# A change to a kernel

A Trainium2 kernel in Tile. Each change is traced through the code before it is run; then its result is given, and at the end why.

## The inputs

From the reference program:

~~~python
D_MODEL = 1024
BATCH = 1
SEQ = 2048
DEPTH = 1
GRID_W = 64
CTX_LEN = 256
MIX_WIDTH = D_MODEL
RG_WIDTH = MIX_WIDTH // 2
RG_BLOCKS = 8
RG_BLOCK = RG_WIDTH // RG_BLOCKS
RG_C = 8.0
CONV_W = 4
CONV_PAD_L = (CONV_W - 1) // 2
CONV_PAD_R = CONV_W - 1 - CONV_PAD_L
HG_WIDTH = MIX_WIDTH - RG_WIDTH
HG_HEAD = 128
HG_HEADS = HG_WIDTH // HG_HEAD
HG_CHUNK = 64
IN_SIZES = (RG_WIDTH, RG_WIDTH, HG_WIDTH, HG_WIDTH, HG_WIDTH, HG_WIDTH, HG_WIDTH)
N_IN = sum(IN_SIZES)
N_GROUPS = 4
EXPERTS_PER_GROUP = 8
N_EXPERTS = N_GROUPS * EXPERTS_PER_GROUP
TOP_K = 2
D_EXPERT = D_MODEL // 2
MOE_BLOCK = 256
ALPHA = (2.0 * DEPTH) ** 0.25
BETA = (8.0 * DEPTH) ** -0.25
LN_EPS = 1e-6
kernel_name = "hymba_rglru_hgrn2_hmoe_deepnorm_prefix"
~~~

## The kernel

This version passes the check below. Parts that the changes do not touch are left out, as marked.

~~~python
from contextlib import ExitStack
import concourse.bass as bass
import concourse.tile as tile
from concourse import mybir
from concourse._compat import with_exitstack
from concourse.masks import make_identity
F32 = mybir.dt.float32
F32R = mybir.dt.float32r
I32 = mybir.dt.int32
U8 = mybir.dt.uint8
U32 = mybir.dt.uint32
AF = mybir.ActivationFunctionType
ALU = mybir.AluOpType
AX = mybir.AxisListType
PSUM = bass.MemoryType.PSUM
DRAM = bass.MemoryType.DRAM
D = 1024
L = 2048
LC = 256
W = 768
PASSES = ((256, 0), (0, 512), (0, 1280))
SPILL = 1280
KC = 8
NTILE = L // 128
ALPHA = 2.0 ** 0.25
EPS = 1e-6
FAR = -3.0e38
# ... lines 28 to 37 stand in the diff
MODS = (4, 8, 4)
TURNS = """
    300fale 000lfae 500aelf 600leaf 100lfae 400alfe 200fale 101lefa 200alfe 220ealf 311ealf 311fale 310flae
    510aelf 610lefa 111lfae 500alfe 111fale 411lefa 210alfe 210ealf 311ealf 311fale 310flae 510aefl 610lefa
    111lfae 500alfe 211fale 412lefa 200alfe 210ealf 311ealf 311fale 310flae 510aelf 610lefa 102lfae 500lfae
# ... lines 43 to 53 left out
def cut(ap, off, dims):
    return bass.AP(tensor=ap.tensor, offset=ap.offset + off, ap=[list(ap.ap[0])] + [[s, n] for s, n in dims])
def rev(ap):
    (s, n) = ap.ap[-1]
    return bass.AP(tensor=ap.tensor, offset=ap.offset + s * (n - 1), ap=[list(ap.ap[0]), [-s, n]])
@with_exitstack
def hymba_kernel(ctx, tc, xT, ctxT, x, small, rows, ada_w, w_in, gate_w, w_out, router_w, w1, w3, w2, out):
    nc = tc.nc
    dve, act, pe, pool, sp = nc.vector, nc.scalar, nc.tensor, nc.gpsimd, nc.sync
    dram = ctx.enter_context(tc.tile_pool(name="dram", bufs=1, space=DRAM))
    modD = dram.tile([1, 4096], F32, name="modD")
    oD = dram.tile([L, 512], F32, name="oD")
    hgD = dram.tile([512, L], F32, name="hgD")
    rgD = dram.tile([512, L], F32, name="rgD")
    qbD = dram.tile([4, 128, SPILL], F32, name="qbD")
    ubD = dram.tile([4, 128, SPILL], F32, name="ubD")
    sbD = dram.tile([4, 128, SPILL], F32, name="sbD")
# ... lines 71 to 77 stand in the diff
    big = ctx.enter_context(ExitStack())
    upool = early.enter_context(tc.tile_pool(name="upool", bufs=1))
    fk = early.enter_context(tc.tile_pool(name="fk", bufs=1))
    hgp = big.enter_context(tc.tile_pool(name="hgp", bufs=1))
    tmp = big.enter_context(tc.tile_pool(name="tmp", bufs=2))
    ca = big.enter_context(tc.tile_pool(name="ca", bufs=1))
    ident = const.tile([128, 128], F32, name="ident")
    make_identity(nc, ident)
    sm = ca.tile([128, 108], F32, name="sm")
    sp.dma_start(sm, small)
# ... lines 88 to 95 left out
    psT = ctx.enter_context(tc.tile_pool(name="psT", bufs=2, space=PSUM))
    psP = early.enter_context(tc.tile_pool(name="psP", bufs=3, space=PSUM))
    psA = early.enter_context(tc.tile_pool(name="psA", bufs=2, space=PSUM))
    psO = early.enter_context(tc.tile_pool(name="psO", bufs=1, space=PSUM))
    start = ctx.enter_context(ExitStack())
    start.enter_context(tc.manual_schedule())
# ... lines 102 to 136 left out
    def level_masks():
        mi = hgp.tile([128, 128], I32, name="mi", tag="km", bufs=3)
        mj = hgp.tile([128, 128], I32, name="mj", tag="km", bufs=3)
        pool.iota(mi, pattern=[[0, 128]], base=0, channel_multiplier=1)
        pool.iota(mj, pattern=[[1, 128]], base=0, channel_multiplier=0)
# ... lines 142 to 144 left out
        for lv in range(7):
            lo, hi = float(1 << lv), float(2 << lv)
            dve.tensor_scalar(mf, mi, lo, None, op0=ALU.is_ge)
            dve.tensor_scalar(mg, mi, hi, None, op0=ALU.is_lt)
            dve.tensor_tensor(masks[:, lv, :], mf, mg, op=ALU.mult)
    ones = const.tile([128, 128], F32, name="ones")
    pool.memset(ones, 1.0)
    tri = const.tile([128, 128], F32, name="tri")
    pool.memset(tri, 1.0)
    pool.affine_select(out=tri, in_=tri, pattern=[[1, 128]], compare_op=ALU.is_gt, fill=0.0, base=0, channel_multiplier=-1)
    iota = const.tile([128, 32], F32, name="iota")
    pool.iota(iota, pattern=[[1, 32]], base=0, channel_multiplier=0, allow_small_or_imprecise_dtypes=True)
    ecol = const.tile([32, 1], F32, name="ecol")
    pool.iota(ecol, pattern=[[0, 1]], base=0, channel_multiplier=1, allow_small_or_imprecise_dtypes=True)
# ... lines 159 to 167 stand in the diff
    pool.memset(nhalf, -0.5)
    dest = const.tile([128, NTILE, 2], I32, name="dest")
    base = const.tile([128, 32], F32, name="base")
    lead_e = const.tile([1, 1], I32, name="lead_e")
    lead_ix = const.tile([128, 2], I32, name="lead_ix")
    etab = const.tile([1, 32], I32, name="etab")
# ... lines 174 to 191 stand in the diff
    sh1, sc1 = ([ca.tile([128, 4, 2], F32, name=n + "ab"[i]) for i in range(2)] for n in ("sh", "sc"))
    def unit_fetch(c0):
        raw = upool.tile([128, KC, 128], F32, name="wr", tag="wr", bufs=NWR)
        sp.dma_start(raw, w_in[c0 // 128])
        return raw
    def unit_split(raw):
        hi = upool.tile([128, KC, 128], F32R, name="wh", tag="wh", bufs=2)
        lo = upool.tile([128, KC, 128], F32R, name="wl", tag="wl", bufs=2)
        split(hi, lo, raw)
        return hi, lo
    def split(hi, lo, raw, eng=dve):
        act.copy(hi, raw)
        eng.tensor_sub(lo, raw, hi.bitcast(F32))
# ... lines 205 to 209 left out
    def fetch_u(p, bi, k, n, pl, tag, bufs):
        q0, x0 = PASSES[p]
        b0, bn = BLOCKS[p][bi]
        src = xT[:, x0 + b0 - q0:x0 + b0 - q0 + bn] if b0 >= q0 else ctxT[:, b0:b0 + bn]
        t = pl.tile([128, n, bn], F32, name="ur", tag=tag, bufs=bufs)
        sp.dma_start(t, src[128 * k:128 * k + 128 * n, :].rearrange("(k p) t -> p k t", p=128))
# ... lines 216 to 218 left out
    places = iter(("F", "K", "wr") * 16)
# ... lines 220 to 237 left out
        for kk in range(2):
# ... lines 239 to 289 left out
        (wh, wl), (uh, ul) = w, u
        ps = psP.tile([128, 512], F32, name="pp", tag="pp")[:, :n]
# ... lines 292 to 298 left out
    def mods():
        for g in range(8):
            acc = tmp.tile([128, 512], F32, name="macc", tag="macc", bufs=1)
            for k in range(KC):
                raw = tmp.tile([128, 512], F32, name="mraw", tag="mraw", bufs=1)
# ... lines 304 to 321 left out
    class Head:
        def __init__(self, h, p):
            self.h, self.p = h, p
            self.F = fk.tile([128, 2, W], F32, name="F", tag="F", bufs=2)
            self.K = fk.tile([128, 2, W], F32, name="K", tag="K", bufs=2)
# ... lines 327 to 348 left out
                pt = psT.tile([128, 4, 128], F32, name="pt", tag="pt")
# ... lines 350 to 359 left out
        def run(self):
# ... lines 361 to 367 left out
            k0 = hgp.tile([128, T], F32, name="k0", tag="km", bufs=3)
# ... lines 369 to 378 left out
            for lv in range(7):
                b = 1 << lv
                nb = T // b
# ... lines 382 to 398 left out
                F = F2
# ... lines 400 to 423 left out
            def chain(d, U, order):
                dve.tensor_copy(S0[d], S[:, h, d, :])
                st, cur = {}, S0[d]
# ... lines 427 to 476 left out
    class Lru:
        def __init__(self, t, p):
            self.t, self.p = t, p
        def conv(self, ps, b0, bn):
            t = self.t
            if b0 == 0:
# ... lines 483 to 485 left out
                self.st = tmp.tile([128, 4, W], F32, name="rgs", tag="rgs", bufs=1)
            xc = self.xc[:, b0:b0 + bn]
            row = 64 if b0 >= PASSES[self.p][0] else bn
# ... lines 489 to 505 left out
        def steps(self):
            t, st, rr = self.t, self.st, self.rr
# ... lines 508 to 527 left out
            if self.p == 2:
                n1 = W - PASSES[1][0]
# ... lines 530 to 548 left out
        def close(self):
            t, p, st = self.t, self.p, self.st
# ... lines 551 to 554 left out
            n1, n0 = (W - PASSES[pp][0] for pp in (1, 0))
# ... lines 556 to 563 left out
    slots = []
    def add(p, c0, blocks, evac, then=None):
# ... lines 566 to 568 left out
    def plan(i, p):
# ... lines 570 to 586 left out
        def finish():
            todo.append(lambda: lru().gelu())
            todo.append(lambda: lru().close())
# ... lines 590 to 600 left out
    for p in range(3):
        parts = [plan(i, p) for i in range(4)]
# ... lines 603 to 610 left out
    for si in range(len(slots), 3, -1):
        a, b, c, d = slots[si - 4:si]
        turn = si == len(slots) or slots[si][0] != d[0] or (si - 4 > 0 and slots[si - 5][0] != a[0])
        if turn and [x[2] for x in (a, b, c, d)] == [0, 1, 0, 1]:
            slots[si - 4:si] = [a, c, b, d]
    units = []
    for sl in slots:
        if sl[:2] not in units:
            units.append(sl[:2])
    uses = [units.index(sl[:2]) for sl in slots]
    last_use = {n: si for si, n in enumerate(uses)}
    last_block = {}
    for si, sl in enumerate(slots):
# ... lines 624 to 631 left out
    def wo_fetch(m):
        while len(wraw) < min(m, KC):
            j = len(wraw)
            if j in (4, 5):
                wraw.append(upool.tile([128, D], F32, name="wr", tag="wr", bufs=2))
            else:
                wraw.append(fk.tile([128, D], F32, name="wor", tag="FK"[j % 2], bufs=2))
# ... lines 639 to 648 left out
    def project():
        raws, ws = [raw0], [w0]
        fill = []
        state = dict(scan=None)
# ... lines 653 to 677 left out
        for _ in build_u(0, 0, u00):
            pass
        for _ in build_u(0, 1, u01):
# ... lines 681 to 732 left out
        for _ in mod:
# ... lines 734 to 750 left out
    with ExitStack() as st:
        fc = st.enter_context(tc.tile_pool(name="fc", bufs=1))
        fp = st.enter_context(tc.tile_pool(name="fp", bufs=2))
        fs = st.enter_context(tc.tile_pool(name="fs", bufs=2))
        st.enter_context(tc.manual_schedule())
        fk4 = [fk.tile([128, 2 * W], F32, name=n, tag=t, bufs=2) for n, t in (("g1", "F"), ("l1g", "K"), ("l1b", "F"), ("l2g", "K"))]
        g1, l1g, l1b, l2g = (t[:, :D] for t in fk4)
        l2b = fc.tile([128, D], F32, name="l2b")
# ... lines 759 to 770 left out
        M, Y, U, E = {}, {}, {}, {}
        scattered = []
        spacer = fc.tile([1, 1], F32, name="spacer")
        def loads(i):
            r0 = 128 * i
# ... lines 776 to 832 left out
            ps = psP.tile([128, 512], F32, name="py", tag="pp")
# ... lines 834 to 842 left out
            dve.tensor_mul(r[:, s], d["ps"], g1[:, s])
# ... lines 844 to 862 left out
        def stores(i):
            r0 = 128 * i
# ... lines 865 to 880 left out
        def top2(i):
# ... lines 882 to 891 left out
            ee = fs.tile([128, 2], F32, name="ee")
# ... lines 893 to 914 left out
            dve.tensor_copy(ee, ei[:, 0:2])
            yield
            dve.tensor_tensor(ho, iota[:, None, :].to_broadcast([128, 2, 32]), ee[:, :, None].to_broadcast([128, 2, 32]), op=ALU.is_equal)
            yield
            dve.tensor_add(both, ho[:, 0, :], ho[:, 1, :])
            E[i] = ee, ho, both
            yield "weights"
            dve.tensor_scalar(c[:, 5:6], c[:, 4:5], 1.0, c[:, 2:3], op0=ALU.add, op1=ALU.mult)
# ... lines 923 to 926 left out
        def count(i):
            ee, ho, both = E.pop(i)
            pc = psA.tile([128, 2, 32], F32, name="pc", tag="pa")
            pe.matmul(pc[:, 0, :], tri, both, start=True, stop=True)
            pe.matmul(pc[:, 1, :], ones, both, start=True, stop=True)
            E[i] = ee, ho, pc
        def place(i):
            ee, ho, pc = E.pop(i)
            pos = fs.tile([128, 32], F32, name="pos")
            dve.tensor_add(pos, pc[:, 0, :], base)
            dve.tensor_add(base, base, pc[:, 1, :])
# ... lines 938 to 944 stand in the diff
                                        in_=tok[:, i, k, :], in_offset=None)
                for other in scattered:
                    tc.declare_no_dep(sc.ins, other.ins, reason="every slot is one token's")
                scattered.append(sc)
        lead = fs.tile([128, 32], F32, name="lead", bufs=1)
        def choose():
            most = fs.tile([128, 8], F32, name="gm")
            which = fs.tile([128, 8], U32, name="gi")
            c = fs.tile([128, 8], F32, name="c")
            dve.max(most, base)
            dve.max_index(which, most, base)
            dve.tensor_copy(lead_e, which[0:1, 0:1])
            dve.tensor_copy(c[:, 0:1], which[:, 0:1])
# ... lines 958 to 964 stand in the diff
        def turn_lead(X):
            pts = []
            for k0 in (0, 4):
                pt = psT.tile([128, 4, 128], F32, name="ptx", tag="pt")
                for k in range(4):
                    pe.transpose(pt[:, k, :], X[:, 128 * (k0 + k):128 * (k0 + k) + 128], ident)
                pts.append(pt)
            return pts
        def ranks():
            key, cmp, oh = (fs.tile([32, 32], F32, name=n, bufs=1) for n in ("key", "cmp", "oh"))
            kcol = fs.tile([32, 1], F32, name="kcol", bufs=1)
            dve.scalar_tensor_tensor(key, base[:32], 32.0, iota[:32], op0=ALU.mult, op1=ALU.subtract)
            dve.scalar_tensor_tensor(key, lead[:32], float(1 << 20), key, op0=ALU.mult, op1=ALU.add)
            dve.tensor_mul(cmp, key, ident[:32, :32])
            dve.tensor_reduce(kcol, cmp, axis=AX.X, op=ALU.add)
            dve.tensor_scalar(cmp, key, kcol, None, op0=ALU.is_gt)
            dve.tensor_reduce(rank, cmp, axis=AX.X, op=ALU.add)
            dve.tensor_scalar(oh, iota[:32], rank, None, op0=ALU.is_equal)
            pt = psA.tile([128, 64], F32, name="ptt", tag="pa")
            pe.matmul(pt[0:1, :32], ecol, oh, start=True, stop=True)
# ... lines 985 to 987 left out
        at = lambda j, f: f(order[j]) if 0 <= j < NTILE else None
        for j in range(-3, NTILE + 4):
# ... lines 990 to 1032 left out
            else:
                for k in range(KC):
# ... lines 1035 to 1042 left out
    early.close()
    tb = ctx.enter_context(tc.tile_pool(name="tb", bufs=1))
    otab = tb.tile([1, 2, NOV + 2], I32, name="otab")
    tabs = tb.tile([32, 6, 32], F32, name="tabs")
    tcol = tb.tile([32, 8], F32, name="tcol")
# ... lines 1048 to 1054 stand in the diff
        dve.tensor_mul(col, base[:32], ident[:32, :32])
        dve.tensor_reduce(ccol, col, axis=AX.X, op=ALU.add)
        yield
        pt = psT.tile([128, 512], F32, name="ptt", tag="pt")
# ... lines 1059 to 1068 stand in the diff
        pe.matmul(pt[:32, 0:1], ident[:32, :32], ov, start=False, stop=True)
        dve.tensor_copy(oend, pt[:32, 0:1])
        dve.tensor_scalar(le, iota[:32], oend, None, op0=ALU.is_ge)
        yield
# ... lines 1073 to 1080 stand in the diff
        pe.matmul(pt[0:1, 0:32], erank, eq, start=True, stop=True)
        pe.matmul(pt[0:1, 32:64], n1, eq, start=True, stop=False)
        pe.matmul(pt[0:1, 32:64], n2, le, start=False, stop=True)
        pe.matmul(pt[0:1, 64:65], ones[:32, 0:1], ov, start=True, stop=True)
        pool.memset(otab, 0)
        dve.tensor_copy(otab[0:1, 0, :NOV], pt[0:1, :NOV])
        dve.tensor_add(otab[0:1, 1, :NOV], pt[0:1, 32:32 + NOV], j128[0:1, :NOV])
# ... lines 1088 to 1094 stand in the diff
        psY = st.enter_context(tc.tile_pool(name="psY", bufs=2, space=PSUM))
        er = st.enter_context(tc.tile_pool(name="er", bufs=NRAW))
        eu = st.enter_context(tc.tile_pool(name="eu", bufs=NUP))
        ed = st.enter_context(tc.tile_pool(name="ed", bufs=NDOWN))
        ex = st.enter_context(tc.tile_pool(name="ex", bufs=2))
        eg = st.enter_context(tc.tile_pool(name="eg", bufs=1))
        g2 = rows_to(eg, "g2", 3 * D, src=modD)
        def piece_src(e, n):
            if n < 8:
                kp = n // 2
                src = (w1, w3)[n % 2][bass.ds(e, 1), 256 * kp:256 * kp + 256, :]
                return src.rearrange("o (k p) f -> p (o k) f", p=128)
            return w2[bass.ds(e, 1), 128 * (n - 8):128 * (n - 8) + 128, :].rearrange("o p (k f) -> p (o k) f", k=2)
        def fetch(e, n, q=sp):
            raw = er.tile([128, 2, 512], F32, name="raw", tag="raw")
            q.dma_start(raw, piece_src(e, n))
            return raw
        def split(raw, n):
            pl = eu if n < 8 else ed
            hi = pl.tile([128, 2, 512], F32R, name="whi", tag="whi")
            lo = pl.tile([128, 2, 512], F32R, name="wlo", tag="wlo")
# ... lines 1116 to 1145 stand in the diff
                for kk in range(2):
# ... lines 1147 to 1187 stand in the diff
                sched.append(many.pop(0))
            if one:
                sched.append(one.pop())
        weights = [{} for _ in range(32)]
# ... lines 1192 to 1210 stand in the diff
            while state["fetch"] < min(m, len(pieces)):
                s_, n = pieces[state["fetch"]]
                raws[s_, n] = fetch(reg(s_), n, q)
                state["fetch"] += 1
        def pump(m):
            while m and state["split"] < len(pieces):
                s_, n = pieces[state["split"]]
                if (n < 8 and 8 * s_ + n - NUP >= state["up"]) or (n >= 8 and 4 * s_ + n - 8 - NDOWN >= state["down"]):
                    return
                weights[s_][n] = split(raws.pop((s_, n)), n)
                state["split"] += 1
                fetch_to(state["split"] + NRAW)
                m -= 1
        if True:
            B = []
# ... lines 1226 to 1276 stand in the diff
        ENG = (mybir.EngineType.SP,)
        nov = nc.values_load(otab[0:1, 0, NOV:NOV + 1], min_val=0, max_val=NOV)
        with tc.For_i(0, nov) as i:
            oe = ex.tile([1, 2], I32, name="oe", tag="oe")
# ... lines 1281 to 1291 stand in the diff
                b.up(kp)
            b.hidden()
            b.turn_hidden()
# ... lines 1295 to 1311 stand in the diff
            if i in ASTAT:
                sq = gp.tile([128, D], F32, name="sq2", bufs=1)
                act.activation(sq, f[i], AF.Identity, scale=-1.0 / D, accum_out=mv[i][:, 0:1])
                act.activation(sq, f[i], AF.Square, bias=mv[i][:, 0:1], accum_out=mv[i][:, 1:2])
            else:
                bs = gs.tile([128, 2, 6], F32, name="bs2")
                for nh in range(2):
                    dve.bn_stats(bs[:, nh, :], f[i][:, 512 * nh:512 * nh + 512])
                dve.bn_aggr(mv[i], bs)
        def scale2(i):
            rs[i] = rstd_of(gs, mv[i][:, 1:2], 1, 1.0 / D if i in ASTAT else 1.0)
        def norm2(i):
# ... lines 1324 to 1330 stand in the diff
                pool.tensor_add(f[i], f[i], l2b)
            sp.dma_start(out[128 * i:128 * i + 128, :], f[i])
        steps = (stats2, scale2, norm2, affine2)
        lag = (0, LAG, LAG + 1, LAG + 2)
        for i in range(NTILE + lag[-1]):
# ... lines 1336 to 1338 left out
def lay(i):
# ... lines 1340 to 1344 left out
    cc = np.stack([i["c"][0], i["c_ctx"]], -1).reshape(KC, 128, 2).transpose(1, 0, 2).reshape(128, 16)
# ... lines 1346 to 1350 left out
    rows = np.concatenate([i["ada_b"][0, 2048:], i["ln1_g"][0], i["ln1_b"][0], i["ln2_g"][0], i["ln2_b"][0],
                           i["router_g_b"][0], i["router_e_b"][0]])[None]
    gw = i["rg_gate_w"][0].reshape(4, 4, 2, 64, 64).transpose(2, 3, 0, 1, 4).reshape(2, 64, 16, 64)
    w_in = i["w_in"][0].reshape(KC, 128, 28, 128).transpose(2, 1, 0, 3)
# ... lines 1355 to 1359 left out
def kernel(**inputs):
# ... lines 1361 to 1366 left out
    for name in _INS:
        a = np.ascontiguousarray(laid[name])
        arrays[f"in_{name}_dram"] = a
        args.append(nc.dram_tensor(f"in_{name}_dram", a.shape, mybir.dt.from_np(a.dtype), kind="ExternalInput").ap())
    args.append(nc.dram_tensor("out_0_dram", (L, D), F32, kind="ExternalOutput").ap())
# ... lines 1372 to 1375 left out
~~~

## The check

Each version is built for the chip and then run in the instruction-level simulator with its race detector on. The run must end, and the outputs must be finite and agree with the reference within bounds. A version can fail by a data race, a semaphore race, a deadlock, NaN or inf, wrong values, a read of memory that it has not written, or a refusal by the build. The simulator fills memory that was never written with NaN and refuses most reads of bytes that still belong to an earlier tile. Tile gives a tile its slot at its first write; tiles of one tag take their slots in the order in which the code first writes them, while other ready work may be reordered; a deadlock over slots is found when the kernel is built.

## Change 1, to the kernel above

~~~diff
--- before.py
+++ after.py
@@ -28,10 +28,10 @@
 ASTAT = ()
 DADD = (13, 14, 15)
 LAG = 1
-NFIX = [3] + [2] * 13 + [1] * 18
-NSB = sum(NFIX)
+ROWS = [288] + [224] * 4 + [176] * 3 + [160] * 2 + [144] * 4 + [128] * 6 + [112] * 2 + [96] + [80] * 9
 NOV = 30
-NRAW, NUP, NDOWN = 10, 9, 4
+LE = L + 128
+NRAW, NUP, NDOWN = 9, 9, 4
 NWR, NUR = 2, 4
 SPOOL = (1,)
 EXTRA = (-9, -8, -2, -1)
@@ -71,7 +71,7 @@
     rsD = dram.tile([4, 2, 128, 4, W], F32, name="rsD")
     u2D = dram.tile([L + 128, D], F32, name="u2D")
     accD = dram.tile([L + 128, D], F32, name="accD")
-    idxD = dram.tile([32 * L, 2], I32, name="idxD")
+    idxD = dram.tile([32 * LE, 2], I32, name="idxD")
     otD = dram.tile([1, 2 * (NOV + 2)], I32, name="otD")
     const = ctx.enter_context(tc.tile_pool(name="const", bufs=1))
     early = ctx.enter_context(ExitStack())
@@ -159,9 +159,11 @@
     nfix = const.tile([32, 1], F32, name="nfix")
     nmore = const.tile([32, 1], F32, name="nmore")
     pool.memset(nfix, 0.0)
-    for v in range(max(NFIX)):
-        pool.tensor_scalar(nmore, ecol, float(sum(n > v for n in NFIX)), None, op0=ALU.is_lt)
+    below = 0
+    for v in sorted(set(ROWS)):
+        pool.tensor_scalar(nmore, ecol, float(sum(n >= v for n in ROWS)), float(v - below), op0=ALU.is_lt, op1=ALU.mult)
         pool.tensor_add(nfix, nfix, nmore)
+        below = v
     tok = const.tile([128, NTILE, 2, 2], I32, name="tok")
     pool.iota(tok.rearrange("p i k o -> p i (k o)"), pattern=[[128, NTILE], [0, 4]], base=0, channel_multiplier=1)
     nhalf = const.tile([128, 4], F32, name="nhalf")
@@ -174,18 +176,19 @@
     rank = const.tile([32, 1], F32, name="rank")
     pool.memset(base, 0.0)
     blank = tmp.tile([128, 512], I32, name="blank", tag="macc", bufs=1)
-    zi = blank[:, 0:256].rearrange("p (r o) -> p r o", o=2)
+    zi = blank[:, 0:272].rearrange("p (r o) -> p r o", o=2)
     pool.memset(zi, 0)
-    pool.iota(zi[:, :, 0], pattern=[[1, 128]], base=L, channel_multiplier=0)
-    zero = blank[:, 256:512].bitcast(F32)
+    pool.iota(zi[:, 0:128, 0], pattern=[[1, 128]], base=L, channel_multiplier=0)
+    pool.iota(zi[:, 128:136, 0], pattern=[[1, 8]], base=L, channel_multiplier=0)
+    zero = blank[:, 272:400].bitcast(F32)
     pool.memset(zero, 0.0)
     def init_tables():
-        rows0 = zero[:, None, :].to_broadcast([128, 4, 256])
+        rows0 = zero[:, None, :].to_broadcast([128, 8, 128])
         for a in range(4):
             pool.dma_start(idxD.rearrange("(p a r) o -> a p (r o)", p=128, a=4)[a], zi.rearrange("p r o -> p (r o)"))
             if a < 3:
                 t, r0 = ((u2D, L), (accD, L), (u2D, 0))[a]
-                pool.dma_start(t[r0:r0 + 128, :].rearrange("p (n c) -> p n c", n=4), rows0)
+                pool.dma_start(t[r0:r0 + 128, :].rearrange("p (n c) -> p n c", n=8), rows0)
             yield
     gw = ca.tile([128, 16, 128], F32, name="gw")
     pool.memset(gw, 0.0)
@@ -938,7 +941,7 @@
             dve.tensor_tensor(ho, ho, pos[:, None, :].to_broadcast([128, 2, 32]), op=ALU.mult)
             sl = fs.tile([128, 2], F32, name="sl")
             dve.tensor_reduce(sl, ho, axis=AX.X, op=ALU.add)
-            dve.scalar_tensor_tensor(dest[:, i, :], ee, float(L), sl, op0=ALU.mult, op1=ALU.add)
+            dve.scalar_tensor_tensor(dest[:, i, :], ee, float(LE), sl, op0=ALU.mult, op1=ALU.add)
             for k in range(2):
                 pool.memset(spacer, 0.0)
                 sc = pool.indirect_dma_start(out=idxD, out_offset=bass.IndirectOffsetOnAxis(ap=dest[:, i, k:k + 1], axis=0),
@@ -958,7 +961,7 @@
             dve.tensor_scalar(lead, iota, c[:, 0:1], None, op0=ALU.is_equal)
             dve.scalar_tensor_tensor(base, lead, 128.0, base, op0=ALU.mult, op1=ALU.max)
             e = nc.values_load(lead_e[0:1, 0:1], engines=(mybir.EngineType.SP,), min_val=0, max_val=31)
-            sp.dma_start(lead_ix, idxD[bass.ds(e * L, 128), :])
+            sp.dma_start(lead_ix, idxD[bass.ds(e * LE, 128), :])
             X = upool.tile([128, D], F32, name="X0", tag="wr", bufs=2)
             pool.indirect_dma_start(out=X, out_offset=None, in_=u2D, in_offset=bass.IndirectOffsetOnAxis(ap=lead_ix[:, 0:1], axis=0))
             return e, X
@@ -1048,7 +1051,7 @@
     start2 = ctx.enter_context(ExitStack())
     start2.enter_context(tc.manual_schedule())
     oh, col, cge, le, eq, j128 = (tabs[:, n, :] for n in range(6))
-    ccol, erank, cnt, nb_, ov, oend, n1, n2 = (tcol[:, n:n + 1] for n in range(8))
+    ccol, erank, cnt, ov, oend, n1, n2 = (tcol[:, n:n + 1] for n in range(7))
     def overflow():
         dve.tensor_scalar(j128, iota[:32], 128.0, None, op0=ALU.mult)
         dve.tensor_scalar(oh, iota[:32], rank, None, op0=ALU.is_equal)
@@ -1059,10 +1062,9 @@
         pe.matmul(pt[:32, 0:1], oh, ecol, start=True, stop=True)
         pe.matmul(pt[:32, 1:2], oh, ccol, start=True, stop=True)
         dve.tensor_copy(erank, pt[:32, 0:1])
-        dve.tensor_copy(cnt, pt[:32, 1:2])
+        dve.tensor_scalar(cnt, pt[:32, 1:2], nfix, None, op0=ALU.subtract)
         dve.tensor_scalar(cge[:, :16], j128[:, :16], cnt, None, op0=ALU.is_lt)
-        dve.tensor_reduce(nb_, cge[:, :16], axis=AX.X, op=ALU.add)
-        dve.tensor_scalar(ov, nb_, nfix, 0.0, op0=ALU.subtract, op1=ALU.max)
+        dve.tensor_reduce(ov, cge[:, :16], axis=AX.X, op=ALU.add)
         yield
         pt = psT.tile([128, 512], F32, name="ptt", tag="pt")
         pe.matmul(pt[:32, 0:1], tri[:32, :32], ov, start=True, stop=False)
@@ -1073,8 +1075,7 @@
         pt = psT.tile([128, 512], F32, name="ptt", tag="pt")
         pe.matmul(pt[:32, :32], ones[:32, :32], le, start=True, stop=True)
         dve.tensor_scalar(eq, pt[:32, :32], ecol, None, op0=ALU.is_equal)
-        dve.tensor_scalar(n1, nfix, 128.0, None, op0=ALU.mult)
-        dve.scalar_tensor_tensor(n1, erank, float(L), n1, op0=ALU.mult, op1=ALU.add)
+        dve.scalar_tensor_tensor(n1, erank, float(LE), nfix, op0=ALU.mult, op1=ALU.add)
         dve.tensor_scalar(n2, ov, -128.0, None, op0=ALU.mult)
         yield
         pt = psT.tile([128, 512], F32, name="ptt", tag="pt")
@@ -1088,7 +1089,6 @@
         dve.tensor_copy(otab[0:1, 0, NOV:NOV + 1], pt[0:1, 64:65])
         sp.dma_start(otD, otab[0:1].rearrange("p a n -> p (a n)"))
     gc = ctx.enter_context(tc.tile_pool(name="gc", bufs=1))
-    l2row = gc.tile([1, D], F32, name="l2row")
     l2b = gc.tile([128, D], F32, name="l2b")
     with ExitStack() as st:
         psH = st.enter_context(tc.tile_pool(name="psH", bufs=4, space=PSUM))
@@ -1116,30 +1116,55 @@
             act.copy(hi, raw)
             dve.tensor_sub(lo, raw, hi.bitcast(F32))
             return hi, lo
+        def gather(row, n):
+            ix = ex.tile([128, 2], I32, name="ix", tag="ix", bufs=8)
+            sp.dma_start(ix[:n], idxD[bass.ds(row, n), :])
+            X = ex.tile([128, D], F32, name="X", tag="X", bufs=3)
+            pool.indirect_dma_start(out=X[:n], out_offset=None, in_=u2D, in_offset=bass.IndirectOffsetOnAxis(ap=ix[:n, 0:1], axis=0))
+            return ix, X
+        def turned(X, n, k0):
+            pt = psT.tile([128, 4, 128], F32, name="ptx", tag="pt")
+            for k in range(4):
+                pe.transpose(pt[:, k, :n], X[:n, 128 * (k0 + k):128 * (k0 + k) + 128], ident[:n, :n])
+            return pt[:, :, :n]
+        def split_rows(xh, xl, pt):
+            act.copy(xh, pt)
+            dve.tensor_sub(xl, pt, xh.bitcast(F32))
+        def down(hh, hl, w, k, py, n):
+            wh, wl = w
+            for nh in range(2):
+                p = py[nh][:n]
+                pe.matmul(p, hh, wh[:, nh, :], start=k == 0, stop=False)
+                pe.matmul(p, hl, wh[:, nh, :], start=False, stop=False)
+                pe.matmul(p, hh, wl[:, nh, :], start=False, stop=k == 3)
+        def put(py, ix, n):
+            y = ex.tile([128, D], F32, name="y", tag="y")
+            for nh in range(2):
+                s = slice(512 * nh, 512 * nh + 512)
+                dve.scalar_tensor_tensor(y[:n, s], py[nh][:n], ix[:n, 1:2].bitcast(F32), g2[:n, s], op0=ALU.mult, op1=ALU.mult)
+            pool.indirect_dma_start(out=accD, out_offset=bass.IndirectOffsetOnAxis(ap=ix[:n, 0:1], axis=0), in_=y[:n], in_offset=None, compute_op=ALU.add)
+        def outputs():
+            return [psY.tile([128, 512], F32, name="pye", tag="py") for _ in range(2)]
         class Block:
-            def __init__(self, row, weights):
-                self.row, self.w = row, weights
+            wide = False
+            def __init__(self, row, n, weights, slot):
+                self.row, self.n, self.w, self.slot = row, n, weights, slot
             def gather(self):
-                self.ix = ex.tile([128, 2], I32, name="ix", tag="ix", bufs=6)
-                sp.dma_start(self.ix, idxD[bass.ds(self.row, 128), :])
-                self.X = ex.tile([128, D], F32, name="X", tag="X")
-                pool.indirect_dma_start(out=self.X, out_offset=None, in_=u2D, in_offset=bass.IndirectOffsetOnAxis(ap=self.ix[:, 0:1], axis=0))
+                self.ix, self.X = gather(self.row, self.n)
+            def places(self):
+                x = ex.tile([128, KC, 2, 128], F32R, name="xx", tag=self.slot, bufs=1)
+                self.xh, self.xl = (x[:, :, i, :self.n] for i in range(2))
             def lead(self, ix, pts):
                 self.ix = ix
-                self.xh = ex.tile([128, KC, 128], F32R, name="xh", tag="xh")
-                self.xl = ex.tile([128, KC, 128], F32R, name="xl", tag="xl")
+                self.places()
                 for k0, pt in zip((0, 4), pts):
-                    act.copy(self.xh[:, k0:k0 + 4, :], pt)
-                    dve.tensor_sub(self.xl[:, k0:k0 + 4, :], pt, self.xh[:, k0:k0 + 4, :].bitcast(F32))
-            def turn(self, k0):
-                if k0 == 0:
-                    self.xh = ex.tile([128, KC, 128], F32R, name="xh", tag="xh")
-                    self.xl = ex.tile([128, KC, 128], F32R, name="xl", tag="xl")
-                pt = psT.tile([128, 4, 128], F32, name="ptx", tag="pt")
-                for k in range(4):
-                    pe.transpose(pt[:, k, :], self.X[:, 128 * (k0 + k):128 * (k0 + k) + 128], ident)
-                act.copy(self.xh[:, k0:k0 + 4, :], pt)
-                dve.tensor_sub(self.xl[:, k0:k0 + 4, :], pt, self.xh[:, k0:k0 + 4, :].bitcast(F32))
+                    split_rows(self.xh[:, k0:k0 + 4, :], self.xl[:, k0:k0 + 4, :], pt)
+            turns = 2
+            def turn(self, i):
+                if i == 0:
+                    self.places()
+                k0 = 4 * i
+                split_rows(self.xh[:, k0:k0 + 4, :], self.xl[:, k0:k0 + 4, :], turned(self.X, self.n, k0))
             def up(self, kp):
                 if kp == 0:
                     self.ps = [psH.tile([128, 512], F32, name="ph", tag="ph") for _ in range(2)]
@@ -1147,41 +1172,77 @@
                     k = 2 * kp + kk
                     for g in range(2):
                         wh, wl = self.w[2 * kp + g]
-                        p = self.ps[g]
+                        p = self.ps[g][:self.n]
                         pe.matmul(p, self.xh[:, k, :], wh[:, kk, :], start=k == 0, stop=False)
                         pe.matmul(p, self.xl[:, k, :], wh[:, kk, :], start=False, stop=False)
                         pe.matmul(p, self.xh[:, k, :], wl[:, kk, :], start=False, stop=k == KC - 1)
             def hidden(self):
-                self.hid = ex.tile([128, 512], F32, name="hid", tag="hid")
-                act.activation(self.hid, self.ps[0], AF.Silu)
-                dve.tensor_mul(self.hid, self.hid, self.ps[1])
+                n = self.n
+                self.hid = ex.tile([128, 512], F32, name="hid", tag="hid", bufs=1)
+                act.activation(self.hid[:n], self.ps[0][:n], AF.Silu)
+                dve.tensor_mul(self.hid[:n], self.hid[:n], self.ps[1][:n])
             def turn_hidden(self):
-                pt = psT.tile([128, 4, 128], F32, name="pth", tag="pt")
-                for k in range(4):
-                    pe.transpose(pt[:, k, :], self.hid[:, 128 * k:128 * k + 128], ident)
-                self.hh = ex.tile([128, 4, 128], F32R, name="hh", tag="hh")
-                self.hl = ex.tile([128, 4, 128], F32R, name="hl", tag="hl")
-                act.copy(self.hh, pt)
-                dve.tensor_sub(self.hl, pt, self.hh.bitcast(F32))
-            def down(self, k):
+                pt = turned(self.hid, self.n, 0)
+                h = ex.tile([128, 2, 4, 128], F32R, name="hx", tag="hx", bufs=1)
+                self.hh, self.hl = (h[:, i, :, :self.n] for i in range(2))
+                split_rows(self.hh, self.hl, pt)
+            def down(self, k, part=0):
                 if k == 0:
-                    self.py = [psY.tile([128, 512], F32, name="pye", tag="py") for _ in range(2)]
-                wh, wl = self.w[8 + k]
-                for nh in range(2):
-                    p = self.py[nh]
-                    pe.matmul(p, self.hh[:, k, :], wh[:, nh, :], start=k == 0, stop=False)
-                    pe.matmul(p, self.hl[:, k, :], wh[:, nh, :], start=False, stop=False)
-                    pe.matmul(p, self.hh[:, k, :], wl[:, nh, :], start=False, stop=k == 3)
-            def put(self):
-                y = ex.tile([128, D], F32, name="y", tag="y")
-                for nh in range(2):
-                    s = slice(512 * nh, 512 * nh + 512)
-                    dve.scalar_tensor_tensor(y[:, s], self.py[nh], self.ix[:, 1:2].bitcast(F32), g2[:, s], op0=ALU.mult, op1=ALU.mult)
-                pool.indirect_dma_start(out=accD, out_offset=bass.IndirectOffsetOnAxis(ap=self.ix[:, 0:1], axis=0), in_=y, in_offset=None, compute_op=ALU.add)
+                    self.py = outputs()
+                down(self.hh[:, k, :], self.hl[:, k, :], self.w[8 + k], k, self.py, self.n)
+            def put(self, part=0):
+                put(self.py, self.ix, self.n)
+            parts = 1
+        class Wide:
+            wide = True
+            turns, parts = 4, 2
+            def __init__(self, row, n, weights, slot):
+                self.row, self.n, self.m, self.w, self.slot = row, n, n // 2, weights, slot
+            def gather(self):
+                self.src = [gather(self.row + self.m * a, self.m) for a in range(2)]
+            def turn(self, i):
+                n, m = self.n, self.m
+                if i == 0:
+                    self.x = ex.tile([128, KC, 2, n], F32R, name="xw", tag=self.slot, bufs=1)
+                a, k0 = i // 2, 4 * (i % 2)
+                s = slice(m * a, m * a + m)
+                split_rows(self.x[:, k0:k0 + 4, 0, s], self.x[:, k0:k0 + 4, 1, s], turned(self.src[a][1], m, k0))
+            def up(self, fb, kp):
+                n = self.n
+                f = slice(128 * fb, 128 * fb + 128)
+                if kp == 0:
+                    self.ps = [psH.tile([128, 512], F32, name="ph", tag="ph") for _ in range(2)]
+                for kk in range(2):
+                    k = 2 * kp + kk
+                    for g in range(2):
+                        wh, wl = self.w[2 * kp + g]
+                        pe.matmul(self.ps[g][:, :2 * n], wh[:, kk, f], self.x[:, k].rearrange("p h t -> p (h t)"), start=k == 0, stop=False)
+                        pe.matmul(self.ps[g][:, :n], wl[:, kk, f], self.x[:, k, 0, :], start=False, stop=k == KC - 1)
+            def hidden(self, fb):
+                n = self.n
+                if fb == 0:
+                    h = ex.tile([128, 2, 4, n], F32R, name="hw", tag="hw", bufs=1)
+                    self.hh, self.hl = h[:, 0], h[:, 1]
+                hid = ex.tile([128, 512], F32, name="hid", tag="hid", bufs=1)
+                a, b = hid[:, :n], hid[:, 256:256 + n]
+                for t, p in ((a, self.ps[0]), (b, self.ps[1])):
+                    dve.tensor_copy(t, p[:, n:2 * n])
+                    dve.tensor_add(t, t, p[:, :n])
+                act.activation(a, a, AF.Silu)
+                dve.tensor_mul(a, a, b)
+                act.copy(self.hh[:, fb, :], a)
+                dve.tensor_sub(self.hl[:, fb, :], a, self.hh[:, fb, :].bitcast(F32))
+            def down(self, k, part):
+                if k == 0:
+                    self.py = outputs()
+                s = slice(self.m * part, self.m * part + self.m)
+                down(self.hh[:, k, s], self.hl[:, k, s], self.w[8 + k], k, self.py, self.m)
+            def put(self, part):
+                put(self.py, self.src[part][0], self.m)
         SP = (mybir.EngineType.SP,)
         SPP = (mybir.EngineType.SP, mybir.EngineType.Pool)
-        many = [r for r in range(32) if NFIX[r] > 1 or r == 0]
-        one = [r for r in range(1, 32) if NFIX[r] == 1]
+        many = [r for r in range(32) if ROWS[r] > 128]
+        one = [r for r in range(32) if ROWS[r] <= 128]
         sched = []
         while many or one:
             if many:
@@ -1192,19 +1253,23 @@
         regs, raws = {0: lead_reg}, {}
         blocks = []
         for s_, r in enumerate(sched):
-            for j in range(NFIX[r]):
-                blocks.append((s_, j, j == NFIX[r] - 1))
+            o = 0 if s_ else 128
+            if o:
+                blocks.append((s_, 0, o, False))
+            blocks.append((s_, o, ROWS[r] - o, True))
         nb = len(blocks)
+        wide = [n > 128 for _, _, n, _ in blocks] + [False]
         def reg(s_):
             if s_ not in regs:
                 regs[s_] = nc.values_load(etab[0:1, sched[s_]:sched[s_] + 1], engines=SP, min_val=0, max_val=31)
             return regs[s_]
         pieces = []
+        place_of = lambda t: 4 if wide[t - 1] and not wide[t] else 1
         for t in range(nb + 1):
-            for kp in range(4):
-                pieces += [(blocks[t][0], 2 * kp + g) for g in range(2)] if t < nb else []
-                if kp == 1 and t:
-                    pieces += [(blocks[t - 1][0], n) for n in range(8, 12)]
+            ups = [(blocks[t][0], n) for n in range(8)] if t < nb else []
+            downs = [(blocks[t - 1][0], n) for n in range(8, 12)] if t else []
+            at_ = 8 if wide[t] or place_of(t) == 4 else 4
+            pieces += ups[:at_] + downs + ups[at_:]
         pieces = list(dict.fromkeys(pieces))
         state = dict(fetch=0, split=0, up=0, down=0)
         def fetch_to(m, q=sp):
@@ -1226,51 +1291,89 @@
             rest = overflow()
             def prepare(t):
                 if t < nb:
-                    s_, j, _ = blocks[t]
-                    B.append(Block(reg(s_) * L + 128 * j, weights[s_]))
+                    s_, o, n, _ = blocks[t]
+                    slot = "xw" if wide[t] or (not wide[t - 1] and B[t - 1].slot == "xs") else "xs"
+                    B.append((Wide if wide[t] else Block)(reg(s_) * LE + o, n, weights[s_], slot))
                     B[t].gather()
             def finish(t):
-                for k in range(4):
-                    B[t].down(k)
-                    if blocks[t][2]:
-                        state["down"] += 1
-                    pump(1)
-                B[t].put()
+                for part in range(B[t].parts):
+                    for k in range(4):
+                        while 8 + k not in B[t].w:
+                            pump(1)
+                        B[t].down(k, part)
+                        if blocks[t][3] and part == B[t].parts - 1:
+                            state["down"] += 1
+                        pump(1)
+                    B[t].put(part)
+            def turns(t, i, j):
+                if t < nb:
+                    for x in range(i * B[t].turns // 4, j * B[t].turns // 4):
+                        B[t].turn(x)
+            def used(t):
+                if blocks[t][3]:
+                    state["up"] += 2
+            def late(t):
+                if t == nb // 2:
+                    sp.dma_start(l2b, rows[0:1, 4096 + 3 * D:4096 + 4 * D].to_broadcast([128, D]))
             fetch_to(2)
-            B.append(Block(reg(0) * L, weights[0]))
+            B.append(Block(reg(0) * LE, 128, weights[0], "xs"))
             prepare(1)
             prepare(2)
             fetch_to(NRAW)
             B[0].lead(lead_ix, lead_pt)
             pump(4)
             for t in range(nb):
-                for kp in range(4):
-                    while 2 * kp + 1 not in B[t].w:
-                        pump(1)
-                    B[t].up(kp)
-                    if kp == 0 and t:
-                        B[t - 1].turn_hidden()
-                    if kp == 2 and t + 1 < nb:
-                        B[t + 1].turn(0)
-                    if kp == 3:
-                        if t + 1 < nb:
-                            B[t + 1].turn(4)
-                        B[t].hidden()
-                    if blocks[t][2]:
-                        state["up"] += 2
-                    pump(2)
-                    if kp == 1 and t:
-                        while 11 not in B[t - 1].w:
+                if wide[t]:
+                    for fb in range(4):
+                        for kp in range(4):
+                            while 2 * kp + 1 not in B[t].w:
+                                pump(1)
+                            B[t].up(fb, kp)
+                            if fb == 0 and kp == 0 and t and not wide[t - 1]:
+                                B[t - 1].turn_hidden()
+                            if fb == 3:
+                                used(t)
+                                pump(2)
+                            elif kp % 2:
+                                pump(1)
+                            if fb == 2 and kp == 2:
+                                turns(t + 1, 0, 2)
+                            if fb == 3 and kp == 1:
+                                turns(t + 1, 2, 4)
+                        if fb == 0 and t:
+                            finish(t - 1)
+                            prepare(t + 2)
+                            late(t)
+                        B[t].hidden(fb)
+                        if fb == 1 and t:
+                            next(rest, 0)
+                else:
+                    at_ = place_of(t)
+                    for kp in range(4):
+                        while 2 * kp + 1 not in B[t].w:
                             pump(1)
+                        B[t].up(kp)
+                        if kp == 0 and t and not wide[t - 1]:
+                            B[t - 1].turn_hidden()
+                        if kp == 2 or (kp == 3 and at_ == 1):
+                            turns(t + 1, 0 if kp == 2 else 2, 2 if kp == 2 else 4)
+                        used(t)
+                        if kp == 3:
+                            B[t].hidden()
+                        pump(2)
+                        if kp == 1 and t and at_ == 1:
+                            finish(t - 1)
+                        if kp == 0:
+                            if t:
+                                prepare(t + 2)
+                            late(t)
+                        if kp == 2 and t:
+                            next(rest, 0)
+                    if at_ == 4 and t:
                         finish(t - 1)
-                    if kp == 0:
-                        if t:
-                            prepare(t + 2)
-                        if t == nb // 2:
-                            sp.dma_start(l2row, rows[0:1, 4096 + 2 * D:4096 + 3 * D])
-                            sp.dma_start(l2b, rows[0:1, 4096 + 3 * D:4096 + 4 * D].to_broadcast([128, D]))
-                    if kp == 2 and t:
-                        next(rest, 0)
+                        turns(t + 1, 2, 4)
+            l2row = er.tile([128, 2, 512], F32, name="raw", tag="raw")
+            sp.dma_start(l2row[0:1].rearrange("p n c -> p (n c)"), rows[0:1, 4096 + 2 * D:4096 + 3 * D])
             B[nb - 1].turn_hidden()
             finish(nb - 1)
         start2.close()
@@ -1281,11 +1384,11 @@
             for k in range(2):
                 sp.dma_start(oe[:, k:k + 1], otD[0:1, bass.ds(i + k * (NOV + 2), 1)])
             e = nc.values_load(oe[0:1, 0:1], engines=ENG, min_val=0, max_val=31)
-            row = nc.values_load(oe[0:1, 1:2], engines=ENG, min_val=0, max_val=32 * L - 128)
-            b = Block(row, {})
+            row = nc.values_load(oe[0:1, 1:2], engines=ENG, min_val=0, max_val=32 * LE - 128)
+            b = Block(row, 128, {}, "xs")
             b.gather()
             b.turn(0)
-            b.turn(4)
+            b.turn(1)
             for n in range(12):
                 b.w[n] = split(fetch(e, n), n)
             for kp in range(4):
@@ -1295,17 +1398,16 @@
             for k in range(4):
                 b.down(k)
             b.put()
+        l2g = [psT.tile([128, 512], F32, name="l2g", tag="pt") for n in range(2)]
+        for n in range(2):
+            pe.matmul(l2g[n], ones[0:1, :], l2row[0:1, n, :], start=True, stop=True)
     with ExitStack() as st:
-        psG = st.enter_context(tc.tile_pool(name="psG", bufs=1, space=PSUM))
         gp = st.enter_context(tc.tile_pool(name="gp", bufs=NTILE))
         gs = st.enter_context(tc.tile_pool(name="gs", bufs=4))
         st.enter_context(tc.manual_schedule())
         f = [gp.tile([128, D], F32, name="f") for _ in range(NTILE)]
         for i in range(NTILE):
             sp.dma_start(f[i], accD[128 * i:128 * i + 128, :])
-        l2g = psG.tile([128, D], F32, name="l2g")
-        for n in range(2):
-            pe.matmul(l2g[:, 512 * n:512 * n + 512], ones[0:1, :], l2row[:, 512 * n:512 * n + 512], start=True, stop=True)
         mv, rs = {}, {}
         def stats2(i):
             mv[i] = gs.tile([128, 2], F32, name="mv2")
@@ -1324,7 +1426,8 @@
             dve.scalar_tensor_tensor(mv[i][:, 0:1], mv[i][:, 0:1], 1.0 if i in ASTAT else -1.0, rs[i], op0=ALU.mult, op1=ALU.mult)
             act.activation(f[i], f[i], AF.Identity, scale=rs[i], bias=mv[i][:, 0:1])
         def affine2(i):
-            dve.tensor_mul(f[i], f[i], l2g)
+            for n in range(2):
+                dve.tensor_mul(f[i][:, 512 * n:512 * n + 512], f[i][:, 512 * n:512 * n + 512], l2g[n])
             if i in DADD:
                 dve.tensor_add(f[i], f[i], l2b)
             else:
~~~

### Trace

1. The diff, hunk by hunk.
 - Constants: `NFIX` (blocks per rank) becomes `ROWS` (rows per rank); `LE = L + 128` is the new expert stride; `NRAW` 10 to 9.
 - `idxD`: 32·2176 rows.
 - `nfix`: now a row count, built over the distinct values of `ROWS`.
 - `blank`: `zi` is 272 columns, `zero` 128 columns; the fills use n=8.
 - `dest`, `lead_ix`: stride `LE`.
 - `overflow`: `cnt` minus `nfix`; `nb_` dropped; `n1` from `nfix` rows.
 - `l2row` leaves `gc` for an `er` slot.
 - `Block` takes n and a slot tag; `Wide` is new; the `ex` tags change.
 - Schedule: `blocks`, `pieces`, `place_of`, `finish`, `turns`, `used`, `late`.
 - Tail: `l2g` in two `psT` tiles, used by `affine2`.

2. `ROWS` length: 1+4+3+2+4+6+2+1+9 = 32. Distinct values sorted: 80, 96, 112, 128, 144, 160, 176, 224, 288. For v=80 the count n>=80 is 32, so ranks below 32 get 80. For v=96 the count is 23, so they gain 16. For v=288 the count is 1, so rank 0 gains 64. The telescoping sum gives `nfix[r] = ROWS[r]`. `is_lt` then `mult` by an immediate is a two-op tensor_scalar with two float immediates.

3. Table fill. `idxD` has 69632 rows; `(p a r)` with p=128, a=4 gives r=136, and 136·2 = 272 columns, matching `zi`. Each group of 136 indices is L..L+127 and then L..L+7, so every filler index lies in 2048..2175, inside `u2D` and `accD` (2176 rows). Do duplicates within a gathered block matter? Those 128 consecutive rows may cross from index L+7 to L, so one block can name index L+3 twice in an accumulate. The DMA page warns that a duplicate's addition is lost. The filler weight column is 0 from `memset(zi, 0)`, and row L of `accD` never reaches `out`, so a lost zero costs nothing. Within one descriptor set the initial layout could formerly be unique; now it is not, but the values are all 0. Does a race detector flag it? Real token rows stay unique within an expert. Whether the detector looks inside one DMA is not shown.
 Expert region: 2176 = 16·136, so each region starts with L.

4. `blank` is [128, 512] int32: zi 0..271, zero 272..399. `rows0` is [128, 8, 128] with a zero step in the middle; the destination `(n c)` with n=8 gives c=128. 8·128 = 1024 = D. Consistent.

5. `dest = ee*LE + sl`. The largest is 31·2176+2047 = 69503, exact in fp32. The lead load `e * LE` for 128 rows is in bounds.

6. Overflow. `cnt = count - nfix`, possibly negative. `cge[:, j] = 128j < cnt` for j<16; the sum is ceil(cnt/128), and 0 for cnt<=0. The largest cnt is 2048-80 = 1968, needing 16. The scalar `nfix` is a [32,1] SBUF tile, legal beside a PSUM input. Rank 0's base gets `max(lead*128, base)`, where the lead is the largest, so cnt is at least 128. `n1 = erank*LE + nfix` is the start of overflow rows and `n2 = -128·ov` serves as before: row = LE·e + nfix + 128(j - before). The old base `j128` plus n1 had nfix·128 as offset, so the same formula holds in rows. The tail block of an overflow: nfix+128·ov < count+128 <= 2176 = LE, so it stays within the expert's region. That is what the extra 128 rows buy. `max_val = 32*LE - 128` bounds it.
 Total overflow blocks: the assignments number 4096. ROWS sum = 288+896+528+320+576+768+224+96+720 = 4416. Can `ov` total exceed `NOV` = 30? With all 4096 in two experts: (2048-288)/128 = 14 and (2048-224)/128 → 15, giving 29. With three experts of about 1365: 9+9+9 = 27. With many, sorted descending, each exceeds by a little: counts are 128 average; 31 ranks all above ROWS needs over 4128 rows, so at most about 30 have an excess. Closed for these inputs.

7. Schedule. `many` is ranks with ROWS>128: 1+4+3+2+4 = 14; `one` has 18. The interleave gives sched[0]=0 (rank 0), provided `many.pop(0)` is first. For s_=0, o=128 gives a 128-row block and then (0,128,160,True), so rank 0 covers 288. Blocks number 33. For s_>0, o=0 and n = ROWS. `wide` flags: block 0 False, block 1 True (160), block 2 = one.pop() = 80, block 3 = 224, and so on alternating; `one` has 18 and `many` 14, so the tail holds narrow blocks in a row.
 The alternation: many, one, many, one... 14 pairs, then the rest of `one` singly (4). So the final blocks are narrow: ranks 14..17, all 128.

8. Wide shapes. n at most 224 in one Wide; 2n = 448 <= 512 fp32, one bank. Rows m=112 per half <= 128. For n=144, m=72; 160, m=80; 176, m=88. `hid[:, 256:256+n]` needs 256+224 = 480. `self.x[:, k]` is [128,2,n], contiguous, so the `p h t` merge is legal. `turned(X, m, k0)` transposes [m,128] into [128,m] with `ident[:m,:m]`. The hi-lo sum: column n..2n holds wh·xl, 0..n holds wh·xh + wl·xh.

9. PSUM accumulation in `Wide.up`. First matmul `start=True` covers columns 0..2n; the second adds on 0..n with `start=False`; the last of the 0..n group has `stop=True`. No matmul with `stop=True` writes columns n..2n: at k=7 the first matmul has `stop=False` over 0..2n and the second, with `stop=True`, writes only :n. The PSUM page says `last_mm` has no observable effect on hardware, and a synchronised read midway is allowed. Would the simulator object? Earlier passing code in `overflow` has `start=True, stop=False` then another over the same region, so it gives no case. The simulator's rule stated is about memory that was never written, and these columns are written here. No failure follows from the stated rules.

10. `hidden`: `dve.tensor_copy(t, p[:, n:2n])` then `tensor_add(t, t, p[:, :n])`: one PSUM input each. `act.activation(a, a, Silu)`. `psH` has 4 bufs and each fb takes two; four fb's rotate. fp32r operands: matmul with moving F32R and stationary F32R `wh[:, kk, f]`, both rounded by act.copy/dve writers into F32R tiles. Widths are even. Narrow: `self.xh[:, k, :]` stationary is [128, n] at stride in tile [KC,2,128]; a step of 1 inside. The output partition count n = 80..128 with `[:self.n]` starts at partition 0. Legal.

11. Slot tags. `xs` and `xw` have bufs=1. Tag `xs` is only narrow: 8·2·128·4 = 8192 bytes. `xw` is up to 8·2·224·4 = 14336. Slot rule: narrow t takes `xw` if t-1 is not wide and B[t-1] is `xs`. Sequence: B0 xs; B1 wide xw; B2 narrow: `wide[t-1]` true, so xs; B3 xw. Each tile for t+1 is first written during t, when t-1 should be finished with its x. B[2]'s xs is written in block 1, after B[0].up ended. B3's xw in block 2 comes after B1's ups. Narrow tail: B28 wide? indices: blocks 1 (rank 0 rest), 2 one, 3 many ... the final many is 27, one at 28, then 29..32. B28 xs, B29: xw, B30: `B[29].slot` is xw, so xs, B31 xw, B32 xs. Fine.
 `t=1` in `prepare(1)`: wide[1] True. `place_of(0)` reads `wide[-1]`, the appended False: 1. `wide[nb]` False.

12. `ix` bufs 8, `X` bufs 3. When t is being run, prepare(t+2) writes X. Wide block takes two X, narrow one. At start: B1 takes 2 X, B2 takes 1: 3 slots. Then at t=1 (wide): fb=0 after kp loop, finish(0), prepare(3) — wide, two gathers into X slots held by B1, whose turns ran in t=0. Turn of B1 in t=0: `turns(1,0,2)` at kp 2, `turns(1,2,4)` at kp 3 with `at_`=1. Both before. Good: slots 0,1 free. B2's X in slot 2, turned at t=1 fb 2 and 3. At t=2 (narrow after wide, at_=4): kp=0 prepare(4), one X → slot 2, freed at t=1. kp=2: `turns(3,0,2)`; the end: finish(1), `turns(3,2,4)`. t=3: prepare(5) wants two: slots 0,1, freed. In the tail one each. No cycle.
 `ix`: live until put. At prepare(t+2) live are t-1 (if finish not yet run), t, t+1, t+2: at t=2, B1 two, B2 one, B3 two, B4 one: 6 of 8.

13. `hx`, `hw` bufs=1. B[t-1].turn_hidden (hx) is written after up(0) of t. hx of t-2 was used in finish(t-2), already done. `hw` for wide t written at fb=0's `hidden`; wide t-2 finished in t-1. Good. `hid` bufs=1: narrow B[t-1].hid is written at end of t-1, read in `turn_hidden` at fb 0 kp 0 of t, before `hidden(0)`. Narrow-narrow: turn_hidden at kp 0, hidden at kp 3. Tag `hid` is shared, shape alike.

14. PSUM `psH` for wide t: fb 0 allocates two while B[t-1]'s narrow ps are already read by hidden. Fine. `psY` 2 bufs: finish of Wide part 0: down uses py pair, put reads, part 1 takes them again. `psT` bufs 2 shared by turns, overflow and turn_hidden. Each `psT` tile that a step of `rest = overflow()` takes is read within that step, as before. Banks: psT 2 + psH 4 + psY 2 = 8.

15. Weight pieces order. For a narrow t after wide (`at_`=8): ups 8 then downs. t=1 wide: ups(0's already deduped; block 0 and 1 share s_=0) and downs of block 0 are (0,8..11). For t=0: ups 0..7. t=1: downs of s_=0 (n 8..11). t=2: ups s1, then downs of block 1 (dup). t=3: ups s2 8, downs s1. Up slots NUP=9: split of n<8 is allowed when `8*s_+n-9 < up`. `used(t)` adds 2 per kp, only if last block of s_. Block 0 is not last, so up stays 0 through t=0: 8 ups of s_0 plus (1,0) allowed (8-9<0); (1,1): 9-9=0 >= 0 blocked. During t=1 `up` grows only in fb 3: 2 per kp. In t=1 `finish(0)` at fb=0 needs 8..11: pieces come before (1,0), so already reachable. Good; down limit: 8+k-8-4 < 0 for k<4.
 t=1 fb 3: up goes 2,4,6,8. t=2: needs (1,0),(1,1): allowed as 9-9=0<8. At t=2 the ups continue to 7: 15-9=6<8. At t=2, downs of s0 used in finish(1) for both parts; last part increments down. t=2 used: 16. Next pieces: t=3 `at_`=8: ups of s2: 16..23 −9 = 7..14. Up after t=1 is 8, so (2,0) index 7<8 allowed. Then the pieces (1,8..11): need index 4..7 −4 = 0..3 < down; they follow (2,7), which needs up > 14, i.e. 16 after t=2. t=3 wide: fb 0 uses all ups (while pump), then finish(2) needs (1,8): split after (2,7), fine, down=4 from finish(1) at end of t=2. Good.
 t=4 narrow: ups s3, then downs s2; finish(3) after all ups. s3 ups need index 24..31−9 = 15..22: up reaches 24 in t=3's fb 3. But does (3,n) get blocked before t=3's needs? In t=3 nothing later than (1,11) is needed. Good.
 Narrow tail: t=29 narrow after narrow: `place_of(29)` = 1, `at_`=4: ups[:4], downs of 28, ups[4:]. In code finish(28) comes after kp=1, needing ups 0..3. Up of s for kp 2,3 come after. Consistent. nb: `ups` is empty, so downs last.
 In a narrow block finish(t-1) when at_=1 at kp==1. For t=28 (wide 27 before), at_=4. Good.

16. Manual schedule deadlock on raw slots: `fetch_to(split+9)` after each split with NRAW=9; fetched minus split is at most 9. In `pump`, the raw tile's last reads are in the split, which frees the slot. Good. Initially `fetch_to(NRAW)`. `l2row` takes the `raw` tag after all pieces: is every piece split by then? By the end of the loop at t=32 it is: the downs of s_31 are split by `finish(31)`, before l2row is allocated. All pieces are fetched by then only if split >= len-9; none remains, so yes. l2row takes the next slot, whose former holder was split. l2row's slot must survive until the `l2g` matmul, which comes after the `For_i` loop. The loop body then fetches 12 raw tiles per trip with the `raw` tag. Is l2row overwritten or waited on? It is held until its reader after the loop. Slots come from a free pool, and `split` releases each raw tile, so the other 8 slots serve the loop: fetch and split alternate one by one. A fixed rotation would instead wait on a release behind the loop. The free pool settles it as far as stated, and this remains the main doubt.

17. Space in bytes per partition: er 9·4096 = 36864; eu 9·8192 = 73728; ed 32768. ex: X 12288, xs 8192, xw 14336, hid 2048, hx 4096, hw 7168, y 8192, ix and oe about 320, in all 56640. g2 4096, l2b 4096. tb about 1056. The printed const tiles come to about 2528. The sum is 211776. "The Trainium skill" page on SBUF gives 224 − 16, about 208 KiB, leaving about 1,000. The margin is thin, but no printed line exceeds it.

18. Tail. `l2g` takes both `pt` slots of `psT`; no later `pt` tile is printed. Its matmuls read `ones[0:1]` and `l2row[0:1, n, :]`, each [1, 512] into one bank; only partition 0 of l2row was written, and only that is read. They finish before `er` closes, and `psT` lives in `ctx`. `affine2` multiplies halves with one PSUM input each. `late` loads l2b at t=16, which happens once whether t is wide or narrow.

19. Weighing. No certain fault emerged: filler duplicates add zero, the row arithmetic stays within `LE`, weight pieces arrive in consumption order, and single-buffer tags turn over in time. Remaining risks, by rank: a space refusal from the thin margin, a slot wait on l2row across `For_i`, an objection to the columns n..2n, which no matmul with `stop=True` writes. The riskiest new access is the l2row read after the loop, closed by its slot being held until `pe.matmul(l2g[n], ones[0:1, :], l2row[0:1, n, :], ...)`. The forecast is that the version passes.

Verdict before the run: it passes the check (chance of passing: 77 in 100).

### Result

The version deadlocked.

~~~text
DeadlockException: Deadlock detected!
Tile raw_20883 (needed by I-20827, BassTileLoopBlock from kernel.py::1382) is waiting for a slot of tag 'raw' (without tag= or offset=, a tile's tag is its name) of pool 'er' (bufs=9); only 1 of that tag's slots is held (by raw_20770), but this control-flow block can't start until as many are free as its body uses.
If the tiles on a line above must be live at the same time, raise bufs= for their tag or give some of them another tag.
  line 1475, in kernel: with tile.TileContext(nc) as tc:
~~~

## Trying a fix

The message says that the `BassTileLoopBlock`, the loop `with tc.For_i(0, nov) as i:`, cannot start until the `raw` slots of its body are free, and that `raw_20770` holds one of the 9. The body fetches 12 pieces, so it asks for all 9. The change allocates `l2row` with `tag="raw"` before the loop, while its only reader, `pe.matmul(l2g[n], ones[0:1, :], l2row[0:1, n, :], ...)`, comes after it. The loop waits for the slot and the slot's reader waits for the loop. Step 16 raised this wait and dismissed it by counting 8 spare slots. `l2row` needs a slot that the body never takes, without new space. Tag `hw` fits: only `Wide.hidden` uses it, its last tile ends in `finish(27)`, and the loop builds only a `Block`. Loading after the loop would serve too, but delays the load.

~~~diff
--- before.py
+++ after.py
@@ -1373,5 +1373,5 @@
                         finish(t - 1)
                         turns(t + 1, 2, 4)
-            l2row = er.tile([128, 2, 512], F32, name="raw", tag="raw")
+            l2row = ex.tile([128, 2, 512], F32, name="l2row", tag="hw", bufs=1)
             sp.dma_start(l2row[0:1].rearrange("p n c -> p (n c)"), rows[0:1, 4096 + 2 * D:4096 + 3 * D])
             B[nb - 1].turn_hidden()
~~~

All 9 `raw` slots are free once the pieces are split, so the loop can start. The 4096 bytes of `l2row` fit in the 7168 of `hw`, so no pool grows, and `ex` stays open until the two matmuls have read the row. The loop's other tags hold nothing across it. Faults that the deadlock may have hidden remain: the thin space total, the columns n to 2n that no matmul with `stop=True` writes, and repeated filler indices. A pass is likelier than not. Chance of passing: 77 in 100.

The patched version stopped with an error in the simulator.

~~~text
ValueError: indirect scatter repeats destination indices within one instruction (index: positions) {2055: [63, 71]} with compute_op=add: trn2 combines the initial value with ONE of those positions' data, not all of them; destination indices must be unique within an indirect DMA
~~~

### A second try, on top of the first

The first fault is gone: the loop got its slots and the build finished. The run shows a second one: a scatter with `compute_op=add` names row 2055, which is `L + 7`, at positions 63 and 71. The fill repeats a run of 136 entries, `L` to `L+127` and then `L` to `L+7`. Row 2055 so stands at entries 135 and 143 of a region, and positions 63 and 71 point to a start of 72, the second half of a `Wide` with 144 rows. The trace's step 3 saw the repeat and called it harmless. It is enough to have 128 distinct fillers in every window of 128 rows, whatever its start: with the filler rows `L` to `L+127`, a period of 128 gives that. `LE` is 17 · 128, so runs of 128 fit: four fills cover 65536 rows, a fifth on 32 partitions the last 4096.

~~~diff
--- before.py
+++ after.py
@@ -177,8 +177,7 @@
     pool.memset(base, 0.0)
     blank = tmp.tile([128, 512], I32, name="blank", tag="macc", bufs=1)
-    zi = blank[:, 0:272].rearrange("p (r o) -> p r o", o=2)
+    zi = blank[:, 0:256].rearrange("p (r o) -> p r o", o=2)
     pool.memset(zi, 0)
-    pool.iota(zi[:, 0:128, 0], pattern=[[1, 128]], base=L, channel_multiplier=0)
-    pool.iota(zi[:, 128:136, 0], pattern=[[1, 8]], base=L, channel_multiplier=0)
+    pool.iota(zi[:, :, 0], pattern=[[1, 128]], base=L, channel_multiplier=0)
     zero = blank[:, 272:400].bitcast(F32)
     pool.memset(zero, 0.0)
@@ -186,5 +185,7 @@
         rows0 = zero[:, None, :].to_broadcast([128, 8, 128])
         for a in range(4):
-            pool.dma_start(idxD.rearrange("(p a r) o -> a p (r o)", p=128, a=4)[a], zi.rearrange("p r o -> p (r o)"))
+            pool.dma_start(idxD[0:32 * L, :].rearrange("(p a r) o -> a p (r o)", p=128, a=4)[a], zi.rearrange("p r o -> p (r o)"))
+            if a == 3:
+                pool.dma_start(idxD[32 * L:32 * LE, :].rearrange("(p r) o -> p (r o)", p=32), zi[0:32].rearrange("p r o -> p (r o)"))
             if a < 3:
                 t, r0 = ((u2D, L), (accD, L), (u2D, 0))[a]
~~~

Every unused row r of `idxD` now holds `L` plus r mod 128, so no window of up to 128 rows repeats a filler, in halves, narrow blocks or overflow blocks, and real tokens lie below `L`. The number of yields is kept, and the fifth fill reaches row 69632, the end of the table. The new risk is one more transfer in the last step of `init_tables`. The scatter that failed lies past several wide halves, so `Wide` has largely run; wrong values remain possible. Chance of passing: 87 in 100.

The patched version passed the check.

The run confirms that the version passes the check; no chip ran it. The patch cures both faults, drops no part of the change and costs one more fill. Positions 63 and 71 do not fix "a start of 72": rank 0's second half starts at 128 + 80 = 208 and gives the same pair. So "lies past several wide halves" is unproven, as that half is only the second.

## Why change 1 failed

The deciding rule comes from the first message: a control-flow block cannot start until as many slots are free as its body uses. Here the body uses all 9 `raw` slots, so a tile live across the loop can hold none of them. Before the change, `l2row` had a `gc` tile of its own.

The second fault has a rule of its own. Destination indices must be unique within one indirect DMA. The Trainium skill's page on DMA says that with accumulate-add only one duplicate's addition lands. The simulator refuses the repeat itself, whatever value is added. Here the fillers carry weight 0 and their rows never reach `out`, so on a chip the lost additions would not change the result.

Before the change, the fill repeated every 128 rows, the stride `L` was a multiple of 128, and each instruction took at most 128 rows. The row of 136 entries broke that period.

On a chip. The build stops while the instructions are being ordered, so no program exists and nothing reaches a chip.

The trace in hindsight. Step 16 reached the exact place of the first fault and closed it wrongly: "the other 8 slots serve the loop: fetch and split alternate one by one". It assumed that slots inside the loop body are granted one at a time, as in straight-line code. The count was available: `range(12)` fetches against `NRAW` = 9, with one slot held by a tile whose reader follows the loop. Step 19 ranked this doubt second and still forecast a pass.

Step 3 found the second fault and excused it by the value: "a lost zero costs nothing". That holds for the output, but it left open whether the check looks inside one DMA, and step 19 then listed "filler duplicates add zero" as settled instead of as a risk. Unique indices would have made the question needless.

Step 19's doubt about the columns n to 2n, which no matmul with `stop=True` writes, proved empty: the patched version keeps them and passes.

Step 6 also slips, without effect on the result. It says of rank 0 that "cnt is at least 128", but `cnt` now has `nfix` subtracted, which is 288 for rank 0, so it can be negative; only the count in `base` is at least 128. Its largest `cnt` of 1968 is only a loose bound: rank 0 goes to the lead and the other ranks are sorted by count, so an expert with 2048 tokens has rank 0 or 1, and `cnt` is at most 2048 - 224 = 1824, which takes 15 blocks. Its three nearly equal experts do give 27 blocks, but that is not the worst case for three: with unequal counts against 288, 224 and 224 rows they can reach 29. `NOV = 30` covers both.

To carry over. When a tile is moved into a tag that a `For_i` body also uses, check whether it is live across the loop, and compare the slots left free with all that the body uses, capped at `bufs`, even if the body frees each tile at once. When the layout of an index table changes, check that every window one scatter can take still names each row once, fillers of weight zero included.
